# A change to a kernel

A Trainium2 kernel in Tile. Each change is traced through the code before it is run; then its result is given, and at the end why.

## The inputs

From the reference program:

~~~python
D_MODEL = 2048
BATCH = 1
SEQ = 256
DEPTH = 1
DEC_BATCH = 8
DEC_SEQ = 4
PAST_LEN = 2048
PAGE_SIZE = 128
N_META = 16
D_FF = 256 * ((8 * D_MODEL // 3 + 255) // 256)
W_POOL = D_MODEL // 2
W_SSM = D_MODEL // 2
POOL_WINDOWS = (2, 4, 8, 16)
N_POOL_GROUPS = len(POOL_WINDOWS)
POOL_GW = W_POOL // N_POOL_GROUPS
POOL_HIST = max(POOL_WINDOWS) - 1
SSM_GS = 16
N_SSM_GROUPS = W_SSM // SSM_GS
SSM_STATE = 64
W_IN = W_POOL + W_SSM + 2 * D_MODEL
RMS_EPS = 1e-6
kernel_name = "gated_pool_s5_macaron_decoder_step"
~~~

The reference program's inputs, by name, type and shape:

~~~text
x_prompt: float32 [1, 256, 2048]
x_sample: float32 [8, 4, 2048]
state_pool: float32 [1, 8, 15, 1024]
state_ssm_re: float32 [1, 8, 64, 64]
state_ssm_im: float32 [1, 8, 64, 64]
meta_tokens: float32 [16, 2048]
norm_ffn1: float32 [1, 2048]
ffn1_w_gate: float32 [1, 2048, 5632]
ffn1_w_up: float32 [1, 2048, 5632]
ffn1_w_down: float32 [1, 5632, 2048]
norm_mix: float32 [1, 2048]
w_in: float32 [1, 2048, 6144]
b_gate: float32 [1, 4096]
pool_w: float32 [1, 4, 256, 256]
pool_scale: float32 [1, 1024]
ssm_lambda_re: float32 [1, 64, 64]
ssm_lambda_im: float32 [1, 64, 64]
ssm_log_dt: float32 [1, 64]
ssm_b_re: float32 [1, 64, 64, 16]
ssm_b_im: float32 [1, 64, 64, 16]
ssm_c_re: float32 [1, 64, 16, 64]
ssm_c_im: float32 [1, 64, 16, 64]
ssm_d: float32 [1, 1024]
glu_w: float32 [1, 1024, 1024]
glu_b: float32 [1, 1024]
w_branch_a: float32 [1, 1024, 2048]
w_branch_b: float32 [1, 1024, 2048]
w_out: float32 [1, 2048, 2048]
norm_ffn2: float32 [1, 2048]
ffn2_w_gate: float32 [1, 2048, 5632]
ffn2_w_up: float32 [1, 2048, 5632]
ffn2_w_down: float32 [1, 5632, 2048]
final_norm: float32 [2048]
~~~

## The kernel

This version passes the check below. Parts that the changes do not touch are left out, as marked.

~~~python
import math
from contextlib import ExitStack
import concourse.bass as bass
import concourse.tile as tile
from concourse import mybir
from concourse.masks import make_identity
from concourse._compat import with_exitstack
F32 = mybir.dt.float32
F32R = mybir.dt.float32r
I32 = mybir.dt.int32
AF = mybir.ActivationFunctionType
ALU = mybir.AluOpType
PSUM = bass.MemoryType.PSUM
DRAM = bass.MemoryType.DRAM
P = 128
D = 2048
KD = D // P
DFF = 5632
NF = DFF // P
NMETA = 16
NPR = 256
NB = 8
NS = 4
NT = NMETA + NPR + NB * NS
NL = NT - NMETA
S0 = NMETA + NPR
EPS = 1e-6
FC = 4
KC = 4
AHEAD = 1
RAW = 4
SETRATE = 1.25
MIXRATE = 2.2
WP = 1024
KW = WP // P
HIST = 15
WINDOWS = (2, 4, 8, 16)
NJ = 32
JB = 2
# ... lines 40 to 45 stand in the diff
RSQRT_BITS = 1597463007.0 - 2147483648.0
TOK = [(0, 128), (128, 128), (256, 48)]
VROWS = {"norm_ffn1": (0, 16), "norm_mix": (16, 16), "norm_ffn2": (32, 16), "final_norm": (48, 16),
         "b_gate": (64, 32), "pool_scale": (96, 8), "ssm_d": (104, 8), "glu_b": (112, 8)}
def host_consts():
    import numpy as np
    c = np.zeros((P, NT + NTV + 2), np.float32)
    c[:, :NT] = 1.0
    c[:, 0] = 0.0
    c[:, S0:NT:NS] = 0.0
    c[:, NT:NT + 16] = np.arange(16)
    c[:, NT + 16:NT + NTV] = 16 * np.arange(NA)
    par = (np.arange(P) // 16) % 2
    c[:, NT + NTV] = par == 0
    c[:, NT + NTV + 1] = par == 1
    s = np.zeros((32, NT), np.float32)
    for b in range(NB):
        s[b, S0 + b * NS] = s[NB + b, S0 + b * NS] = 1.0
# ... lines 64 to 66 left out
def nm(g, s):
    g.uid += 1
    return f"{s}_{g.uid}"
def weight_order():
    def cols(name, c0, kd):
        return [(name, k0, KC, c0) for k0 in range(0, kd, KC)]
    def ffn_order(i):
        out = []
        down = lambda c: [(f"ffn{i}_w_down", c * FC, FC, q * 256) for q in range(8)]
        for p in range(NF // 2):
            out += cols(f"ffn{i}_w_gate", p * 256, KD) + cols(f"ffn{i}_w_up", p * 256, KD)
# ... lines 78 to 81 left out
    for p in range(KW // 2):
        out += cols("w_in", WP + p * 256, KD)
    for p in range(KW // 2):
        out += cols("w_in", p * 256, KD)
    out += [("pool_w", 0, 4, 0), ("pool_w", 4, 4, 0)]
    for p in range(KD // 2):
        out += cols("w_in", 2 * WP + p * 256, KD) + cols("w_branch_a", p * 256, KW)
    for p in range(KD // 2):
        out += cols("w_in", 2 * WP + D + p * 256, KD)
    for p in range(KW // 2):
        out += cols("glu_w", p * 256, KW)
    for p in range(KD // 2):
        out += cols("w_branch_b", p * 256, KW)
# ... lines 95 to 97 left out
class Weights:
# ... lines 99 to 103 left out
    def load(self):
# ... lines 105 to 107 left out
        name, k0, kk, c0 = self.order[i]
        if name == "pool_w":
            src = g.I[name][0].rearrange("g (k p) c -> p (g k) c", p=P)[:, k0:k0 + kk]
        else:
            src = g.I[name][0][k0 * P:(k0 + kk) * P, c0:c0 + 256].rearrange("(k p) c -> p k c", p=P)
        self.raw[i] = self.pool.tile([P, KC, 256], F32, tag="raw", name=nm(g, "raw"), bufs=RAW)
        g.nc.sync.dma_start(self.raw[i], src)
        self.loaded += 1
    def high(self):
        i = self.nhi
        if i < len(self.order):
            hi = self.pool.tile([P, KC, 256], F32R, tag="whi", name=nm(self.g, "whi"), bufs=AHEAD + 2)
            self.g.nc.scalar.copy(hi, self.raw[i])
            self.parts[i] = hi
            self.nhi += 1
    def low(self):
        i = self.nlo
        if i < len(self.order):
            raw, hi = self.raw.pop(i), self.parts[i]
            lo = self.pool.tile([P, KC, 256], F32R, tag="wlo", name=nm(self.g, "wlo"), bufs=AHEAD + 2)
# ... lines 128 to 130 left out
    def take(self, *key):
# ... lines 132 to 134 left out
        return self.parts.pop(i)
def setup(ctx, tc, I):
    g = Ctx()
    nc = tc.nc
    g.tc, g.nc, g.I = tc, nc, I
    g.uid = 0
    g.side, g.rate, g.owed, g.post, g.paused = None, 0, 0.0, [], False
    g.dram = ctx.enter_context(tc.tile_pool(name="dram", bufs=1, space=DRAM))
    g.const = ctx.enter_context(tc.tile_pool(name="const", bufs=1))
    g.w = Weights(g, ctx.enter_context(tc.tile_pool(name="wpool", bufs=2)))
    g.act = ctx.enter_context(tc.tile_pool(name="act", bufs=1))
    g.parts = {"X": (g.act, 2 * KD)}
    g.psum = ctx.enter_context(tc.tile_pool(name="psum", bufs=5, space=PSUM))
    g.psaux = ctx.enter_context(tc.tile_pool(name="psaux", bufs=3, space=PSUM))
    g.ident = g.const.tile([P, P], F32, name="ident")
    make_identity(nc, g.ident)
    g.ones = g.const.tile([P, P], F32, name="ones")
    nc.vector.memset(g.ones, 1.0)
    g.vec = g.const.tile([P, 120], F32, name="vec")
    g.hc = g.const.tile([P, NT + NTV + 2], F32, name="hc")
    g.isc = g.dram.tile([32, JB, NT], F32R, name="isc")
    return g
def load_vectors(g, pool):
    nc, I = g.nc, g.I
# ... lines 159 to 169 stand in the diff
def step(g):
    g.w.high()
    flush(g)
    g.w.low()
    g.w.load()
    g.owed += g.rate
    while g.owed >= 1.0:
        g.owed -= 1.0
        got = next(g.side, None) if g.side is not None else None
        if got is None:
            g.side = None
        if got == PAUSE:
            g.rate, g.owed, g.paused = 0, 0.0, True
def flush(g):
    post, g.post = g.post, []
    for f in post:
        f()
def drain(g):
    while g.side is not None:
        if next(g.side, None) is None:
            g.side = None
def mm3(g, ps, wh, wl, x, start, stop):
    mm = g.nc.tensor.matmul
    mm(ps, wh, x[0], start=start, stop=False)
    mm(ps, wh, x[1], start=False, stop=False)
    mm(ps, wl, x[0], start=False, stop=stop)
def bank(g, name, aux=False):
    return (g.psaux if aux else g.psum).tile([P, 512], F32, tag="ps", name=nm(g, name))
def part(g, which, n):
    pool, bufs = g.parts[which]
    return pool.tile([P, NT], F32R, tag=which, name=nm(g, which), bufs=bufs)[:, :n]
def split(g, src, n, which, scale=None):
    nc = g.nc
    hi, lo = part(g, which, n), part(g, which, n)
    if scale is None:
        nc.scalar.copy(hi, src)
        nc.vector.tensor_tensor(lo, src, hi.bitcast(F32), ALU.subtract)
    else:
        nc.scalar.activation(hi, src, AF.Copy, scale=scale)
        nc.vector.scalar_tensor_tensor(lo, src, scale, hi.bitcast(F32), ALU.mult, ALU.subtract)
    return hi, lo
def splits(g, srcs, n, which):
    nc = g.nc
    out = [(part(g, which, n), part(g, which, n)) for _ in srcs]
    for (hi, lo), src in zip(out, srcs):
        nc.scalar.copy(hi, src)
    for (hi, lo), src in zip(out, srcs):
        nc.vector.tensor_tensor(lo, src, hi.bitcast(F32), ALU.subtract)
    return out
class Norm:
    def __init__(self, g, gain, n, which):
        self.g, self.gain, self.n, self.which = g, gain, n, which
# ... lines 222 to 237 stand in the diff
    def square(self, xt):
        g, n, nc = self.g, self.n, self.g.nc
        if self.acc is None:
            self.acc = g.act.tile([P, NT], F32, tag="acc", name=nm(g, "acc"))[:, :n]
            nc.scalar.activation(self.acc, xt, AF.Square)
        else:
# ... lines 244 to 278 stand in the diff
                xn = pool.tile([P, NT], F32, tag="gs", name=nm(g, "xn"), bufs=2)[:, :n]
                nc.vector.scalar_tensor_tensor(xn, xt, vcol(g, self.gain, m), pr, ALU.mult, ALU.mult)
            if held is not None:
                nc.vector.tensor_tensor(held[1], held[2], held[0].bitcast(F32), ALU.subtract)
            if xt is not None:
# ... lines 284 to 300 stand in the diff
    nc, I = g.nc, g.I
# ... lines 302 to 325 stand in the diff
    for k0 in range(0, kd, KC):
        if before is not None:
            before(k0 // KC)
        wh, wl = g.w.take(name, k0, KC, c0)
        for kk in range(KC):
            k = k0 + kk
            for f in range(2):
                fs = slice(f * P, (f + 1) * P)
                mm3(g, ps[f], wh[:, kk, fs], wl[:, kk, fs], xs[k], k == 0, k == kd - 1)
        step(g)
    return ps
def ffn(g, pool, norm, i, hpart, done, before=None):
    nc, n = g.nc, norm.n
    h = []
    nchunk = NF // FC
# ... lines 341 to 346 stand in the diff
            for ps in pg:
                t = pool.tile([P, NT], F32, tag="gs", name=nm(g, "gs"), bufs=2)[:, :n]
                nc.vector.tensor_tensor(t, ps, norm.r, ALU.mult)
                nc.scalar.activation(t, t, AF.Silu)
                gs.append(t)
        g.post.append(gated)
        pu = proj(g, f"ffn{i}_w_up", p * 256, norm.x, n, KD)
        def upped():
            us = [pool.tile([P, NT], F32, tag="us", name=nm(g, "us"), bufs=2)[:, :n] for _ in range(2)]
            for f in range(2):
                nc.vector.tensor_tensor(us[f], pu[f], norm.r, ALU.mult)
            for f in range(2):
# ... lines 359 to 364 stand in the diff
    def down(c):
        for q in range(8):
            wh, wl = g.w.take(f"ffn{i}_w_down", c * FC, FC, q * 256)
            pss = []
            for dd in range(2):
                ds_ = slice(dd * P, (dd + 1) * P)
                ps = bank(g, "dn")[:, :n]
                for kk in range(FC):
                    mm3(g, ps, wh[:, kk, ds_], wl[:, kk, ds_], h[c * FC + kk], kk == 0, kk == FC - 1)
                pss.append(ps)
            def out(m=q * 2, pss=pss):
                for dd in range(2):
                    added(m + dd, pss[dd])
                if c == nchunk - 1:
                    done(m)
            step(g)
            g.post.append(out)
# ... lines 382 to 386 left out
def dexp(g, pool, dst, src):
    nc = g.nc
    shape = [P, NJ]
    a, n, q, rd = (pool.tile(shape, F32, tag=f"ex{i}", name=nm(g, "ex")) for i in range(4))
    ni = pool.tile(shape, I32, tag="exi", name=nm(g, "exi"))
    nc.vector.tensor_scalar(a, src, -100.0, 89.0, ALU.max, ALU.min)
# ... lines 393 to 402 left out
    nc.vector.tensor_tensor(dst, q, ni.bitcast(F32), ALU.mult)
def ssm_setup(g):
    nc, I, tc = g.nc, g.I, g.tc
    V = nc.vector
    tt, ts_, stt = V.tensor_tensor, V.tensor_scalar, V.scalar_tensor_tensor
    C = g.const
    g.rdec = C.tile([P, NJ], F32, name="rdec")
    g.clhs = [C.tile([P, NJ, 32], F32, name=f"clhs{i}") for i in range(3)]
    g.esc = [g.dram.tile([P, 3, JB, NT], F32, name=f"esc{b}") for b in range(NJ // JB)]
    g.bsc = [g.dram.tile([P, 3 * JB, P], F32R, name=f"bsc{b}") for b in range(NJ // JB)]
    tv = g.hc[:, NT:NT + NTV]
    with ExitStack() as cs_:
        sp = cs_.enter_context(tc.tile_pool(name="ssmset", bufs=1))
        T = lambda name, shape, **k: sp.tile(shape, F32, name=nm(g, name), tag=name, **k)
        pr = T("pr", [96, P])
# ... lines 418 to 421 left out
        for _ in range(3):
            yield 1
        V.tensor_copy(pr[64:96].rearrange("j (a p) -> j a p", a=2), ld[64:96].unsqueeze(2).to_broadcast([32, 2, 64]))
        ps = bank(g, "pt", aux=True)
# ... lines 426 to 429 left out
        dt, th, f, fh = T("dt", [P, NJ]), T("th", [P, NJ]), T("f", [P, NJ]), T("fh", [P, NJ])
# ... lines 431 to 444 left out
        lbr, lbi, cr, ci, dn, t0 = (T(f"l{i}", [P, NJ]) for i in range(6))
        nr = T("nr", [P, NJ])
        yield 1
        c1 = ExitStack()
        sp = c1.enter_context(tc.tile_pool(name="ssmtab", bufs=1))
        T = lambda name, shape, **k: sp.tile(shape, F32, name=nm(g, name), tag=name, **k)
# ... lines 451 to 501 left out
        for b in range(NJ // JB):
            ee = T("ee", [P, 3, JB, NT], bufs=2)
            e0 = T("e0", [P, JB, NT])
            t2 = T("e1", [P, JB, NT])
# ... lines 506 to 542 left out
        sp = cs_.enter_context(tc.tile_pool(name="ssmmat", bufs=1))
        T = lambda name, shape, **k: sp.tile(shape, F32, name=nm(g, name), tag=name, **k)
        h0 = [T(f"h0{i}", [P, NB, NJ]) for i in range(2)]
        for i, name in enumerate(("state_ssm_re", "state_ssm_im")):
            src = I[name][0].rearrange("b (j a) p -> (b j) (a p)", a=2)
# ... lines 548 to 570 left out
        SB = [P, NJ, 16]
        bb = [T(f"bb{i}", SB) for i in range(2)]
        for i, name in enumerate(("ssm_b_re", "ssm_b_im")):
            nc.gpsimd.dma_start(bb[i], I[name][0].rearrange("(j a) p c -> (a p) j c", a=2))
        bc = lambda t: t.unsqueeze(2).to_broadcast(SB)
        m1, m2 = T("q0", SB), T("q1", SB)
        bx = [T(f"q{i + 2}", SB) for i in range(3)]
# ... lines 578 to 587 left out
        cs = [T(f"cs{i}", [P, 8, 64]) for i in range(3)]
        for i, name in enumerate(("ssm_c_im", "ssm_c_re")):
            nc.gpsimd.dma_start(cs[2 - i], I[name][0].rearrange("(i g) c p -> (g c) i p", i=8))
        tt(cs[0], cs[1], cs[2], ALU.subtract)
        yield 1
        cx = [T(f"cx{i}", [P, 8, 2, 64]) for i in range(3)]
        for i in range(3):
            for a in range(2):
                ts_(cx[i][:, :, a], cs[i], g.hc[:, NT + NTV + a:NT + NTV + a + 1], None, ALU.mult)
                yield 1
        G = 4
        bds = {}
        def spread(h, i):
            if i == 0:
                bds[h] = T("bd", [P, G, 3, P], bufs=2)
                nc.gpsimd.memset(bds[h], 0.0)
            hj = slice(h * G, (h + 1) * G)
            bv = bds[h][:, :, i, :96].rearrange("p j (r a c) -> p j r a c", r=3, a=2)
            for a in range(2):
                for r in range(3):
                    nc.scalar.copy(bv[a * 64:(a + 1) * 64, :, r, a], bx[i][a * 64:(a + 1) * 64, hj])
            for r in range(2):
                nc.scalar.copy(bds[h][:, :, i, 96 + r * NB:96 + (r + 1) * NB], ah[i][:, :, hj].rearrange("p b j -> p j b"))
        def turned(h, q, jj, bl):
            ps = bank(g, "bt", aux=True)
            for i in range(3):
                nc.tensor.transpose(ps[:, i * P:(i + 1) * P], bds[h][:, q * JB + jj, i], g.ident)
# ... lines 615 to 621 stand in the diff
                    yield 1
            if h >= 1:
                for q in range(G // JB):
                    bl = sp.tile([P, 3 * JB, P], F32R, name=nm(g, "bl"), tag="bl", bufs=2)
                    for jj in range(JB):
# ... lines 627 to 639 stand in the diff
                for ii in range(4):
                    nc.tensor.transpose(ps[:, ii * P:(ii + 1) * P], cx[i][:, q * 4 + ii].rearrange("p a s -> p (a s)"), g.ident)
                nc.scalar.activation(g.clhs[i][:, q * 16:(q + 1) * 16].rearrange("p j c -> p (j c)"), ps,
                                     AF.Copy, scale=-1.0 if i == 1 else 1.0)
                yield 1
class Scan:
    def __init__(self, g, sp, usc, stk):
        self.g, self.sp, self.usc, self.up = g, sp, usc, stk
        self.st = g.mix.tile([P, 2, NB + 1, NJ], F32, name="states")
        self.stk = [sp.tile([P, JB, NT], F32R, name=f"stk{i}") for i in range(2)]
        for t in self.stk:
            g.nc.gpsimd.dma_start(t[96:], g.isc)
        self.sparts = []
        self.yps = {}
    def tile(self, name, bufs):
        return self.sp.tile([P, JB, NT], F32, tag=name, name=nm(self.g, name), bufs=bufs)
    def load(self, sb):
        g, sp, nc = self.g, self.sp, self.g.nc
        i, half = divmod(sb, 4 // JB)
        ee = sp.tile([P, 3, JB, NT], F32, tag="ee", name=nm(g, "ee"), bufs=2)
        bl = sp.tile([P, 3 * JB, P], F32R, tag="bl", name=nm(g, "bl"), bufs=1)
        nc.gpsimd.dma_start(self.stk[sb % 2][:96], self.up[i][half * JB:(half + 1) * JB].rearrange("j r t -> r j t"))
        nc.gpsimd.dma_start(bl, g.bsc[sb])
        nc.gpsimd.dma_start(ee, g.esc[sb])
        if half == 0:
            self.u = sp.tile([P, NL], F32, tag="u", name=nm(g, "u"), bufs=2)
            nc.gpsimd.dma_start(self.u, self.usc[i])
        return dict(ee=ee, bl=bl, bu={}, u=self.u)
    def into(self, sb, s, k):
        ri, jj = ((2, 0), (2, 1), (1, 0), (1, 1), (0, 0), (0, 1))[k]
        if jj == 0:
            s["bu"][ri] = self.tile("bu", BUFS)
        ps = bank(self.g, "bu", aux=True)[:, :NT]
        self.g.nc.tensor.matmul(ps, s["bl"][:, jj * 3 + ri], self.stk[sb % 2][:, jj], start=True, stop=True)
        self.g.nc.scalar.copy(s["bu"][ri][:, jj], ps)
    def outof(self, sb, s):
        g = self.g
        i, half = divmod(sb, 4 // JB)
        if half == 0:
            self.yps[i] = bank(g, "yps", aux=True)[:, :NL]
        for jj in range(JB):
            o = (half * JB + jj) * 32
            for k, h in enumerate((2, 1, 0)):
                g.nc.tensor.matmul(self.yps[i][o:o + 32], g.clhs[h][:, sb * JB + jj], s["k"][h][:, jj, NMETA:],
                                   start=k == 0, stop=k == 2)
    def act(self, i, u):
        g, nc = self.g, self.g.nc
        y = g.act.tile([P, NT], F32, tag="acc", name=nm(g, "gy"))[:, :NL]
# ... lines 688 to 692 left out
        nc.scalar.activation(w, w, AF.Sigmoid, scale=2.0 * 0.044715 * math.sqrt(2.0 / math.pi))
# ... lines 694 to 699 left out
        tt = nc.vector.tensor_tensor
# ... lines 701 to 707 left out
        for jj in range(JB):
# ... lines 709 to 730 left out
    def run(self):
        nb = NJ // JB
# ... lines 733 to 739 left out
        for sb in range(nb):
# ... lines 741 to 743 left out
            for n, row in enumerate(rows):
                row()
                if nxt is not None and 5 <= n < 11:
                    self.into(sb + 1, nxt, n - 5)
                if prev is not None and n == 3:
                    self.outof(sb - 1, prev)
                    if sb % (4 // JB) == 0:
                        acts = self.act((sb - 1) // (4 // JB), prev["u"])
                yield 1
                if acts is not None and n >= 6 and next(acts, None) is None:
# ... lines 754 to 758 left out
    def store(self, O, sp):
        g, nc = self.g, self.g.nc
        for ri in range(2):
            src = self.st[:, ri].rearrange("p k j -> p (k j)")
            sm = O[6 + ri][0].rearrange("b (j a) p -> (b j) (a p)", a=2)
            pm = O[4 + ri][0, 0].rearrange("(j a) p -> j (a p)", a=2)
            for c0, cn, dst in ((0, NJ, pm), (NJ, P, sm[0:P]), (NJ + P, P, sm[P:2 * P])):
                ps = bank(g, "so", aux=True)
                nc.tensor.transpose(ps[:cn, :P], src[:, c0:c0 + cn], g.ident)
                so = sp.tile([P, P], F32, tag="so", name=nm(g, "so"), bufs=2)
                nc.scalar.copy(so[:cn], ps[:cn, :P])
                nc.gpsimd.dma_start(dst, so[:cn])
                yield 1
class Pool:
    def __init__(self, g, O):
# ... lines 774 to 803 stand in the diff
            tt(s2[:, 2 * k - 1:S0], s[:, 2 * k - 1:S0], s[:, k - 1:S0 - k], ALU.add)
            tt(e2[:, :, 2 * k - 1:], es[:, :, 2 * k - 1:], es[:, :, k - 1:LE - k], ALU.add)
            s, es, k, a = s2, e2, 2 * k, a ^ 1
# ... lines 807 to 822 stand in the diff
    gsc = [g.dram.tile([P, NL], F32, name=f"gsc{m}") for m in range(KD)]
    usc, stks, merged = [], [], []
    Z = lambda: g.act.tile([P, NT], F32, tag="sq", name=nm(g, "z"), bufs=2)[:, :NL]
    def u_in(i, ps):
        u = Z_(i)
        nc.scalar.copy(u, ps[:, NMETA:])
        hi, lo = uparts[i % 2]
        nc.scalar.copy(hi, ps)
        nc.vector.tensor_tensor(lo, ps, hi.bitcast(F32), ALU.subtract)
        uk = g.dram.tile([P, NL], F32, name=nm(g, "usc"))
        nc.sync.dma_start(uk, u)
        stk = g.dram.tile([4, 96, NT], F32R, name=nm(g, "stk"))
        for k, x in enumerate((hi, lo, hi)):
            nc.gpsimd.dma_start(stk[:, k * 32:(k + 1) * 32], x)
        usc.append(uk)
        stks.append(stk)
    Z_ = lambda i: Z()
    def gate(ps, c):
        z = Z()
        nc.scalar.activation(z, ps, AF.Sigmoid, bias=vcol(g, "b_gate", c))
        return z
    with ExitStack() as cm:
        g.mix = cm.enter_context(g.tc.tile_pool(name="mix", bufs=1))
        with ExitStack() as cs:
            sp = cs.enter_context(g.tc.tile_pool(name="scan", bufs=1))
            scan = Scan(g, sp, usc, stks)
# ... lines 849 to 865 stand in the diff
                if q % 2 == 0:
                    wh, wl = g.w.take("pool_w", 2 * q, 4, 0)
                for f in range(2):
                    ps = bank(g, "pw")[:, :NL]
                    for k in range(2):
                        fs = slice(f * P, (f + 1) * P)
                        kk = 2 * (q % 2) + k
                        mm3(g, ps, wh[:, kk, fs], wl[:, kk, fs], dparts[2 * q + k], k == 0, k == 1)
                    g.post.append(lambda i=2 * q + f, ps=ps: aparts.append(
                        split(g, ps, NL, "Y", vcol(g, "pool_scale", i))))
                if q % 2:
                    step(g)
            for p in range(KD // 2):
                pg = proj(g, "w_in", 2 * WP + p * 256, live, NL, KD)
                z = []
                g.post.append(lambda: z.extend(gate(pg[f], 2 * p + f) for f in range(2)))
                pa = proj(g, "w_branch_a", p * 256, aparts, NL, KW)
# ... lines 883 to 886 left out
                g.post.append(gated)
            for p in range(KD // 2):
                pg = proj(g, "w_in", 2 * WP + D + p * 256, live, NL, KD)
                def gated(p=p, pg=pg):
                    for f in range(2):
                        nc.sync.dma_start(gsc[2 * p + f], gate(pg[f], KD + 2 * p + f))
                g.post.append(gated)
            flush(g)
            drain(g)
        mixb = cm.enter_context(g.tc.tile_pool(name="mixb", bufs=1))
        g.side, g.rate = scan.store(O, mixb), 0.5
        s2 = []
        for p in range(KW // 2):
            ps = proj(g, "glu_w", p * 256, scan.sparts, NL, KW)
            def glu(p=p, ps=ps):
                z, y = [Z() for _ in range(2)], [mixb.tile([P, NL], F32, tag="y", name=nm(g, "y"), bufs=2) for _ in range(2)]
                for f in range(2):
                    m = 2 * p + f
                    hi, lo = scan.sparts[m]
                    nc.scalar.activation(z[f], ps[f], AF.Sigmoid, bias=vcol(g, "glu_b", m))
# ... lines 907 to 909 left out
                s2.extend(splits(g, y, NL, "Y"))
            g.post.append(glu)
        for p in range(KD // 2):
            T = lambda name: mixb.tile([P, NL], F32, tag=name, name=nm(g, name), bufs=4)
            zm = []
            for f in range(2):
                z, ma = T("zb"), T("ma")
                nc.gpsimd.dma_start(z, gsc[2 * p + f])
                nc.gpsimd.dma_start(ma, msc[2 * p + f])
                zm.append((z, ma))
            ps = proj(g, "w_branch_b", p * 256, s2, NL, KW)
            def merge(ps=ps, zm=zm):
                for f, (z, ma) in enumerate(zm):
                    nc.vector.tensor_tensor(z, ps[f], z, ALU.mult)
                    nc.vector.tensor_tensor(z, z, ma, ALU.add)
                merged.extend(splits(g, [z for z, _ in zm], NL, "X"))
            g.post.append(merge)
        flush(g)
    return merged
# ... lines 929 to 975 stand in the diff
    g = setup(ctx, tc, I)
    nc = g.nc
    n1 = Norm(g, "norm_ffn1", NT, "X")
    n2 = Norm(g, "norm_mix", NT, "X")
    xsc = [g.dram.tile([P, NL], F32, name=f"xsc{m}") for m in range(KD)]
    with ExitStack() as c1:
        xpool = c1.enter_context(tc.tile_pool(name="xp1", bufs=1))
        fpool = c1.enter_context(tc.tile_pool(name="ffn1", bufs=1))
        g.parts["H"] = (fpool, 4 * FC)
# ... lines 985 to 995 stand in the diff
        g.w.load()
        def before(c):
            if c == 0:
                fetch(2)
# ... lines 1000 to 1026 stand in the diff
        n3 = Norm(g, "norm_ffn2", NL, "Y")
        g.x = [xpool.tile([P, NT], F32, tag="x", name=f"xx{m}", bufs=KD) for m in range(KD)]
        for m in range(KD):
            nc.gpsimd.dma_start(g.x[m][:, NMETA:], xsc[m])
        for p in range(KD // 2):
            ps = proj(g, "w_out", p * 256, merged, NL, KD)
            def out(p=p, ps=ps):
                xs = [g.x[2 * p + f][:, NMETA:] for f in range(2)]
                for f in range(2):
                    nc.vector.tensor_tensor(xs[f], ps[f], xs[f], ALU.add)
                n3.add(xs)
            g.post.append(out)
        done, close = final(g, c2, O)
        ffn(g, fpool, n3, 2, "X", done)
        flush(g)
        flush(g)
        close()
INS = ["x_prompt", "x_sample", "state_pool", "state_ssm_re", "state_ssm_im", "meta_tokens",
       "norm_ffn1", "ffn1_w_gate", "ffn1_w_up", "ffn1_w_down", "norm_mix", "w_in", "b_gate", "pool_w",
       "pool_scale", "ssm_lambda_re", "ssm_lambda_im", "ssm_log_dt", "ssm_b_re", "ssm_b_im", "ssm_c_re",
       "ssm_c_im", "ssm_d", "glu_w", "glu_b", "w_branch_a", "w_branch_b", "w_out", "norm_ffn2",
       "ffn2_w_gate", "ffn2_w_up", "ffn2_w_down", "final_norm"]
OUTS = [(1, NPR, D), (NB, NS, D), (1, 1, HIST, WP), (1, NB, HIST, WP),
        (1, 1, 64, 64), (1, 1, 64, 64), (1, NB, 64, 64), (1, NB, 64, 64)]
def kernel(**inputs):
# ... lines 1052 to 1057 left out
    I = {n: nc.dram_tensor(f"in_{n}", a.shape, mybir.dt.from_np(a.dtype), kind="ExternalInput").ap()
         for n, a in arrays.items()}
    O = [nc.dram_tensor(f"out_{i}", s, F32, kind="ExternalOutput").ap() for i, s in enumerate(OUTS)]
    with tile.TileContext(nc) as tc, ExitStack() as ctx:
        body(ctx, tc, I, O)
    r = run_bass_kernel_spmd(nc, [{f"in_{n}": a for n, a in arrays.items()}], core_ids=[0])
    return tuple(r.results[0][f"out_{i}"] for i in range(len(OUTS)))
~~~

## The check

Each version is built for the chip and then run in the instruction-level simulator with its race detector on. The run must end, and the outputs must be finite and agree with the reference within bounds. A version can fail by a data race, a semaphore race, a deadlock, NaN or inf, wrong values, a read of memory that it has not written, or a refusal by the build. The simulator fills memory that was never written with NaN and refuses most reads of bytes that still belong to an earlier tile. Tile gives a tile its slot at its first write; tiles of one tag take their slots in the order in which the code first writes them, while other ready work may be reordered; a deadlock over slots is found when the kernel is built.

## Change 1, to the kernel above

~~~diff
--- before.py
+++ after.py
@@ -40,6 +40,8 @@
 NA = S0 // 16
 NTV = 16 + NA
 PAUSE = 2
+FILL = 3
+LAG = 6
 BUFS = 6
 KUFS = 6
 MAGIC = 12582912.0
@@ -159,11 +161,13 @@
     vr = pool.tile([P, P], F32, name="vr")
     for name, (r0, n) in VROWS.items():
         src = I[name] if name == "final_norm" else I[name][0]
-        nc.scalar.dma_start(vr[r0:r0 + n], src.rearrange("(k p) -> k p", p=P))
-    ps = bank(g, "vt", aux=True)
-    nc.tensor.transpose(ps[:, :120], vr[:120], g.ident[:120, :120])
-    nc.vector.tensor_copy(g.vec, ps[:, :120])
+        nc.gpsimd.dma_start(vr[r0:r0 + n], src.rearrange("(k p) -> k p", p=P))
     nc.gpsimd.dma_start(g.hc, I["consts"])
+    def turn(r0, n):
+        ps = bank(g, "vt", aux=True)
+        nc.tensor.transpose(ps[:, :n], vr[:n], g.ident[:n, :n])
+        nc.vector.tensor_copy(g.vec[:, r0:n], ps[:, r0:n])
+    return turn
 def vcol(g, name, i):
     c = VROWS[name][0] + i
     return g.vec[:, c:c + 1]
@@ -222,16 +226,18 @@
         self.x = []
         self.acc = None
         self.sqs = []
-        self.r = None
-    def add(self, xts, add=None):
+        self.ss = self.r = None
+        self.toks = [(0, P), (P, P), (n - P, P)]
+    def add(self, xts, squares=True):
         g, n, nc = self.g, self.n, self.g.nc
         new = [(part(g, self.which, n), part(g, self.which, n)) for _ in xts]
         gain = [vcol(g, self.gain, len(self.x) + i) for i in range(len(xts))]
         for (hi, lo), xt, c in zip(new, xts, gain):
             nc.scalar.activation(hi, xt, AF.Copy, scale=c)
-        self.summed(add)
-        for xt in xts:
-            self.square(xt)
+        if squares:
+            self.summed()
+            for xt in xts:
+                self.square(xt)
         for (hi, lo), xt, c in zip(new, xts, gain):
             nc.vector.scalar_tensor_tensor(lo, xt, c, hi.bitcast(F32), ALU.mult, ALU.subtract)
         self.x.extend(new)
@@ -244,35 +250,40 @@
             sq = g.act.tile([P, NT], F32, tag="sq", name=nm(g, "sq"), bufs=2)[:, :n]
             nc.scalar.activation(sq, xt, AF.Square)
             self.sqs.append(sq)
-    def summed(self, add=None):
+    def summed(self):
         for sq in self.sqs:
-            (add or self.g.nc.vector.tensor_tensor)(self.acc, self.acc, sq, ALU.add)
+            self.g.nc.vector.tensor_tensor(self.acc, self.acc, sq, ALU.add)
         self.sqs.clear()
-    def toks(self):
-        return [(0, P), (P, P), (self.n - P, P)]
-    def inverse(self, meanwhile=None):
+    def inverse(self):
         g, nc = self.g, self.g.nc
-        self.summed()
-        ps = bank(g, "ss", aux=True)
-        for i, (t0, tn) in enumerate(self.toks()):
-            nc.tensor.matmul(ps[:, 2 * i:2 * i + 2], self.acc[:, t0:t0 + tn], g.ones[:, :2], start=True, stop=True)
         y = g.act.tile([P, 3], F32, tag="rt", name=nm(g, "rt"))
-        rsqrt(g, y, ps[:, 0:6:2], [P, 3])
-        dg = g.act.tile([P, 3, P], F32, tag="dg", name=nm(g, "dg"))
-        nc.vector.tensor_tensor(dg, g.ident.unsqueeze(1).to_broadcast([P, 3, P]),
-                                y.unsqueeze(2).to_broadcast([P, 3, P]), ALU.mult)
-        if meanwhile is not None:
-            meanwhile()
+        if self.ss is None:
+            self.summed()
+            ps = bank(g, "ss", aux=True)
+            for i, (t0, tn) in enumerate(self.toks):
+                nc.tensor.matmul(ps[:, 2 * i:2 * i + 2], self.acc[:, t0:t0 + tn], g.ones[:, :2], start=True, stop=True)
+            rsqrt(g, y, ps[:, 0:6:2], [P, 3])
+        else:
+            nc.vector.tensor_reduce(y, self.ss, mybir.AxisListType.X, ALU.add)
+            rsqrt(g, y, y, [P, 3])
+        return y
+    def begin(self):
+        g = self.g
+        y = self.inverse()
+        self.dg = g.act.tile([P, 3, P], F32, tag="dg", name=nm(g, "dg"))
+        g.nc.vector.tensor_tensor(self.dg, g.ident.unsqueeze(1).to_broadcast([P, 3, P]),
+                                  y.unsqueeze(2).to_broadcast([P, 3, P]), ALU.mult)
+    def spread(self):
+        g = self.g
         pr = bank(g, "rb", aux=True)
-        for i, (t0, tn) in enumerate(self.toks()):
-            nc.tensor.matmul(pr[:, t0:t0 + tn], g.ones, dg[:, i], start=True, stop=True)
+        for i, (t0, tn) in enumerate(self.toks):
+            g.nc.tensor.matmul(pr[:, t0:t0 + tn], g.ones, self.dg[:, i, :tn], start=True, stop=True)
         return pr[:, :self.n]
     def finish(self):
         self.r = self.g.act.tile([P, NT], F32, tag="rs_y", name=nm(self.g, "rs_y"), bufs=1)[:, :self.n]
-        self.g.nc.vector.tensor_copy(self.r, self.inverse())
-    def scaled(self, xts, pool, meanwhile):
+        self.g.nc.vector.tensor_copy(self.r, self.spread())
+    def scaled(self, xts, pool, pr):
         g, n, nc = self.g, self.n, self.g.nc
-        pr = self.inverse(meanwhile)
         held = None
         for m, xt in enumerate(list(xts) + [None]):
             if xt is not None:
@@ -284,17 +295,18 @@
                 held = part(g, self.which, n), part(g, self.which, n), xn
                 nc.scalar.copy(held[0], xn)
                 self.x.append(held[:2])
+                yield 1
 def rsqrt(g, y, src, shape):
     V = g.nc.vector
-    v, t = (g.act.tile(shape, F32, tag=f"rv{i}", name=nm(g, "rv")) for i in range(2))
+    v, h, t = (g.act.tile(shape, F32, tag=f"rv{i}", name=nm(g, "rv")) for i in range(3))
     q = g.act.tile(shape, I32, tag="rq", name=nm(g, "rq"))
     V.tensor_scalar(v, src, 1.0 / D, EPS, ALU.mult, ALU.add)
+    V.tensor_scalar(h, src, 0.5 / D, 0.5 * EPS, ALU.mult, ALU.add)
     V.tensor_scalar(q, v.bitcast(I32), -0.5, RSQRT_BITS, ALU.mult, ALU.add)
-    V.tensor_scalar(v, v, 0.5, None, ALU.mult)
     cur = q.bitcast(F32)
     for _ in range(3):
         V.tensor_tensor(t, cur, cur, ALU.mult)
-        V.tensor_tensor(t, t, v, ALU.mult)
+        V.tensor_tensor(t, t, h, ALU.mult)
         V.scalar_tensor_tensor(y, t, 1.5, cur, ALU.subtract, ALU.mult)
         cur = y
 def load_x(g, tp, norm):
@@ -302,24 +314,37 @@
     xp = I["x_prompt"][0]
     xs = I["x_sample"].rearrange("b s d -> (b s) d")
     Q = KC * P
+    NQ = D // Q
     tks = []
+    norm.ss = tp.tile([P, 3, NQ], F32, name="ss")
+    nc.vector.memset(norm.ss, 1.0)
+    norm.toks = [(NMETA, P), (NMETA + P, P), (S0, NB * NS)]
+    rest = NB * NS + NMETA
     def fetch(c):
         cs = slice(c * Q, (c + 1) * Q)
         tk = [tp.tile([P, Q], F32, tag=f"tok{i}", name=nm(g, "tok"), bufs=2) for i in range(3)]
-        nc.sync.dma_start(tk[0][0:NMETA], I["meta_tokens"][:, cs])
-        nc.sync.dma_start(tk[0][NMETA:P], xp[0:P - NMETA, cs])
-        nc.sync.dma_start(tk[1], xp[P - NMETA:2 * P - NMETA, cs])
-        nc.sync.dma_start(tk[2][0:NMETA], xp[2 * P - NMETA:NPR, cs])
-        nc.sync.dma_start(tk[2][NMETA:48], xs[:, cs])
+        nc.sync.dma_start(tk[0], xp[0:P, cs])
+        nc.sync.dma_start(tk[1], xp[P:2 * P, cs])
+        nc.sync.dma_start(tk[2][:NB * NS], xs[:, cs])
+        nc.sync.dma_start(tk[2][NB * NS:rest], I["meta_tokens"][:, cs])
         tks.append(tk)
     def turn(c):
+        tk = tks[c]
+        place = [(tk[0], 0, P, NMETA), (tk[1], 0, P, NMETA + P), (tk[2], 0, NB * NS, S0),
+                 (tk[2], NB * NS, NMETA, 0)]
+        pss = []
         for f in range(KC):
-            m = c * KC + f
-            ps = bank(g, "tx", aux=True)
-            for i, (t0, tn) in enumerate(TOK):
-                nc.tensor.transpose(ps[:, t0:t0 + tn], tks[c][i][:tn, f * P:(f + 1) * P], g.ident[:tn, :tn])
-            norm.add([ps[:, :NT]], nc.gpsimd.tensor_tensor)
-            nc.vector.tensor_copy(g.x[m], ps[:, :NT])
+            ps = bank(g, "tx", aux=f % 4 != 3)
+            for t, r0, rn, c0 in place:
+                nc.tensor.transpose(ps[:, c0:c0 + rn], t[r0:r0 + rn, f * P:(f + 1) * P],
+                                    g.ident[r0:r0 + rn, r0:r0 + rn])
+            pss.append(ps[:, :NT])
+            norm.add([pss[f]], False)
+            nc.vector.tensor_copy(g.x[c * KC + f], pss[f])
+        for i, t in enumerate(tk):
+            tn = P if i < 2 else rest
+            sq = tp.tile([P, Q], F32, tag="sqt", name=nm(g, "sqt"), bufs=1)
+            nc.scalar.activation(sq[:tn], t[:tn], AF.Square, accum_out=norm.ss[:tn, i, c:c + 1])
     return fetch, turn
 def proj(g, name, c0, xs, n, kd, before=None):
     ps = [bank(g, "pj")[:, :n] for _ in range(2)]
@@ -341,6 +366,8 @@
     def gate_up(p):
         gs = []
         pg = proj(g, f"ffn{i}_w_gate", p * 256, norm.x, n, KD, before if p == 0 else None)
+        if p == 0:
+            norm.begin()
         def gated():
             if norm.r is None:
                 norm.finish()
@@ -359,6 +386,8 @@
                 nc.vector.tensor_tensor(us[f], us[f], gs[f], ALU.mult)
             h.extend(splits(g, us, n, hpart))
         g.post.append(upped)
+        if p == 0 and before is not None:
+            g.started()
     def added(m, ps):
         xm = g.x[m][:, NT - n:]
         nc.vector.scalar_tensor_tensor(xm, ps, 0.5, xm, ALU.mult, ALU.add)
@@ -615,7 +644,15 @@
             b3 = bl[:, jj * 3:jj * 3 + 3].rearrange("p i s -> p (i s)")
             nc.scalar.copy(b3, ps[:, :3 * P])
             tt(b3[64:96 + NB], ps[64:96 + NB, :3 * P], b3[64:96 + NB].bitcast(F32), ALU.subtract)
+        ind = T("ind", [32, NT])
+        nc.gpsimd.dma_start(ind, I["starts"])
+        indr = sp.tile([32, JB, NT], F32R, name="indr")
         for h in range(NJ // G + 1):
+            if h == NJ // G:
+                for jj in range(JB):
+                    nc.vector.tensor_copy(indr[:, jj], ind)
+                nc.gpsimd.dma_start(g.isc, indr)
+                yield PAUSE
             if h < NJ // G:
                 for i in range(3):
                     spread(h, i)
@@ -627,13 +664,6 @@
                         turned(h - 1, q, jj, bl)
                         yield 1
                     nc.gpsimd.dma_start(g.bsc[(h - 1) * (G // JB) + q], bl)
-        ind = T("ind", [32, NT])
-        nc.gpsimd.dma_start(ind, I["starts"])
-        indr = sp.tile([32, JB, NT], F32R, name="indr")
-        for jj in range(JB):
-            nc.vector.tensor_copy(indr[:, jj], ind)
-        nc.gpsimd.dma_start(g.isc, indr)
-        yield PAUSE
         for i in range(3):
             for q in range(2):
                 ps = bank(g, "ct", aux=True)
@@ -774,30 +804,37 @@
         self.g, self.O = g, O
         pool, bufs = g.parts["Y"]
         T = lambda: pool.tile([P, NT], F32, tag="Y", name=nm(g, "pt"), bufs=bufs)
-        self.u, self.d = T(), T()
+        self.u, self.d = [T(), T()], T()
         self.s = [T(), T()]
         LE = HIST + NS
         cut = lambda t, k: t[:, k * NB * LE:(k + 1) * NB * LE].rearrange("p (b t) -> p b t", t=LE)
         t1, t2 = T(), T()
-        self.e, self.f = cut(t1, 0), [cut(t1, 1), cut(t2, 0)]
+        self.e, self.f = [cut(t1, 0), cut(t1, 1)], [cut(t2, 0), cut(t2, 1)]
         self.LE = LE
-        self.hist = {}
-    def fetch(self, i):
+    def fetch(self, p):
         g = self.g
-        h = g.mix.tile([NB * HIST, P], F32, tag="hist", name=nm(g, "hist"), bufs=2)
-        g.nc.gpsimd.dma_start(h, g.I["state_pool"][0].rearrange("b t w -> (b t) w")[:, i * P:(i + 1) * P])
-        self.hist[i] = h
-    def tile(self, i, ps):
-        g, nc, O = self.g, self.g.nc, self.O
-        tt, stt = nc.vector.tensor_tensor, nc.vector.scalar_tensor_tensor
-        w = WINDOWS[i // 2]
-        u, d, LE = self.u, self.d[:, :NL], self.LE
+        self.hist = g.mix.tile([NB * HIST, 2 * P], F32, tag="hist", name=nm(g, "hist"), bufs=1)
+        src = g.I["state_pool"][0].rearrange("b t w -> (b t) w")
+        g.nc.gpsimd.dma_start(self.hist, src[:, p * 2 * P:(p + 1) * 2 * P])
+    def turn(self, p):
+        g, n = self.g, NB * HIST
         th = bank(g, "ph", aux=True)
-        nc.tensor.transpose(th[:, :NB * HIST], self.hist.pop(i), g.ident[:NB * HIST, :NB * HIST])
-        nc.scalar.copy(u, ps)
-        e = self.e
-        nc.scalar.copy(e[:, :, :HIST], th[:, :NB * HIST].rearrange("p (b t) -> p b t", t=HIST))
-        nc.scalar.copy(e[:, :, HIST:], ps[:, S0:].rearrange("p (b s) -> p b s", s=NS))
+        for f in range(2):
+            g.nc.tensor.transpose(th[:, f * n:(f + 1) * n], self.hist[:, f * P:(f + 1) * P], g.ident[:n, :n])
+        for f in range(2):
+            g.nc.scalar.copy(self.e[f][:, :, :HIST], th[:, f * n:(f + 1) * n].rearrange("p (b t) -> p b t", t=HIST))
+    def tiles(self, p, pss, out):
+        g, nc = self.g, self.g.nc
+        for u, e, ps in zip(self.u, self.e, pss):
+            nc.scalar.copy(u, ps)
+            nc.scalar.copy(e[:, :, HIST:], ps[:, S0:].rearrange("p (b s) -> p b s", s=NS))
+        for f in range(2):
+            out.append(self.means(WINDOWS[p], self.u[f], self.e[f]))
+        g.post.append(lambda: self.keep(p))
+    def means(self, w, u, e):
+        g, LE = self.g, self.LE
+        tt, stt = g.nc.vector.tensor_tensor, g.nc.vector.scalar_tensor_tensor
+        d = self.d[:, :NL]
         s, es, k, a = u, e, 1, 0
         while k < w:
             s2, e2 = self.s[a], self.f[a]
@@ -807,16 +844,19 @@
         stt(d[:, :NPR], s[:, NMETA:S0], 1.0 / w, u[:, NMETA:S0], ALU.mult, ALU.subtract)
         stt(d[:, NPR:].rearrange("p (b s) -> p b s", s=NS), es[:, :, HIST:], 1.0 / w, e[:, :, HIST:],
             ALU.mult, ALU.subtract)
+        return split(g, d, NL, "Y")
+    def keep(self, p):
+        g, nc, O = self.g, self.g.nc, self.O
+        nt = NT - (S0 - HIST)
         tp = bank(g, "po", aux=True)
-        nt = NT - (S0 - HIST)
-        nc.tensor.transpose(tp[:nt, :P], u[:, S0 - HIST:], g.ident)
-        up = g.mix.tile([nt, P], F32, tag="up", name=nm(g, "up"), bufs=2)
-        nc.scalar.copy(up, tp[:nt, :P])
-        cs = slice(i * P, (i + 1) * P)
+        for f in range(2):
+            nc.tensor.transpose(tp[:nt, f * P:(f + 1) * P], self.u[f][:, S0 - HIST:], g.ident)
+        up = g.mix.tile([nt, 2 * P], F32, tag="up", name=nm(g, "up"), bufs=1)
+        nc.scalar.copy(up, tp[:nt, :2 * P])
+        cs = slice(p * 2 * P, (p + 1) * 2 * P)
         nc.gpsimd.dma_start(O[2][0, 0, :, cs], up[:HIST])
         nc.gpsimd.dma_start(O[3][0, :, HIST - NS:, cs], up[HIST:])
-        return split(g, d, NL, "Y")
-def mixer(g, norm, O):
+def mixer(g, norm, O, ps0):
     nc = g.nc
     live = [(a[:, NMETA:], b[:, NMETA:]) for a, b in norm.x]
     msc = [g.dram.tile([P, NL], F32, name=f"msc{m}") for m in range(KD)]
@@ -849,17 +889,16 @@
             pool = Pool(g, O)
             uparts = [(part(g, "Y", NT), part(g, "Y", NT)) for _ in range(2)]
             for p in range(KW // 2):
-                ps = proj(g, "w_in", WP + p * 256, norm.x, NT, KD)
+                ps = proj(g, "w_in", WP + p * 256, norm.x, NT, KD) if p else ps0
                 g.post += [lambda i=2 * p + f, q=ps[f]: u_in(i, q) for f in range(2)]
                 if p == 0:
                     g.side, g.rate = scan.run(), MIXRATE
-                    g.owed = -2 * MIXRATE
+                    g.owed = -LAG * MIXRATE
             dparts, aparts = [], []
             for p in range(KW // 2):
-                for f in range(2):
-                    pool.fetch(2 * p + f)
-                ps = proj(g, "w_in", p * 256, norm.x, NT, KD)
-                g.post += [lambda i=2 * p + f, q=ps[f]: dparts.append(pool.tile(i, q)) for f in range(2)]
+                pool.fetch(p)
+                ps = proj(g, "w_in", p * 256, norm.x, NT, KD, lambda c, p=p: pool.turn(p) if c == 3 else None)
+                g.post.append(lambda p=p, ps=ps: pool.tiles(p, ps, dparts))
             flush(g)
             nc.gpsimd.dma_start(O[3][0, :, :HIST - NS], g.I["state_pool"][0, :, NS:])
             for q in range(4):
@@ -929,47 +968,50 @@
 def final(g, ctx, O):
     nc = g.nc
     yp = ctx.enter_context(g.tc.tile_pool(name="yout", bufs=1))
-    toks = ((0, P), (P, P), (2 * P, NB * NS))
-    ys = [yp.tile([tn, D], F32, name=f"y{i}") for i, (t0, tn) in enumerate(toks)]
     norm = Norm(g, "final_norm", NL, "Y")
+    toks = norm.toks
+    ys = [yp.tile([P, D], F32, name=f"y{i}") for i in range(3)]
     held = []
     def turn(m, four):
+        pss = []
         for i, (t0, tn) in enumerate(toks):
             ps = bank(g, "ty", aux=True)
             for q in range(4):
-                nc.tensor.transpose(ps[:tn, q * P:(q + 1) * P], four[q][:, t0:t0 + tn], g.ident)
-            eng = nc.scalar.copy if i == 0 else nc.vector.tensor_copy
-            eng(ys[i][:, m * P:(m + 4) * P], ps[:tn])
+                nc.tensor.transpose(ps[:, q * P:(q + 1) * P], four[q][:, t0:t0 + tn], g.ident)
+            pss.append(ps)
+        return pss
+    def keep(m, four):
+        for i, ps in enumerate(turn(m, four)):
+            eng = nc.vector.tensor_copy if i == 1 else nc.scalar.copy
+            eng(ys[i][:, m * P:(m + 4) * P], ps)
     def done(m):
         norm.summed()
         for k in (m, m + 1):
-            xm = g.x[k][:, NMETA:]
-            norm.square(xm)
+            norm.square(g.x[k][:, NMETA:])
+        for k in (m, m + 1):
             xg = yp.tile([P, NL], F32, tag="xg", name=nm(g, "xg"), bufs=8)
-            nc.scalar.activation(xg, xm, AF.Copy, scale=vcol(g, "final_norm", k))
+            nc.scalar.activation(xg, g.x[k][:, NMETA:], AF.Copy, scale=vcol(g, "final_norm", k))
             held.append(xg)
-        if m % 4 == 2:
-            g.post.append(lambda four=list(held): turn(m - 2, four))
+        if m % 4 == 2 and m < KD - 2:
+            g.post.append(lambda four=list(held): keep(m - 2, four))
             held.clear()
     def close():
         norm.summed()
-        ss = yp.tile([P, 3], F32, name="ssq")
-        nc.vector.memset(ss, 1.0)
-        ps = bank(g, "ssq", aux=True)
-        for i, (t0, tn) in enumerate(toks):
-            nc.tensor.matmul(ps[:tn, 2 * i:2 * i + 2], norm.acc[:, t0:t0 + tn], g.ones[:, :2], start=True, stop=True)
-            nc.vector.tensor_copy(ss[:tn, i:i + 1], ps[:tn, 2 * i:2 * i + 1])
-        r = yp.tile([P, 3], F32, name="fr")
-        rsqrt(g, r, ss, [P, 3])
+        r = norm.inverse()
+        pss = turn(KD - 4, held)
+        c1 = (KD - 4) * P
+        cut = NPR + NB * NS - 2 * P
         dst = (O[0][0, 0:P], O[0][0, P:2 * P], O[1].rearrange("b s d -> (b s) d"))
-        for i, (t0, tn) in enumerate(toks):
-            for q in range(2):
-                y = ys[i][:, q * 1024:(q + 1) * 1024]
-                if q == 0:
-                    nc.vector.tensor_scalar(y, y, r[:tn, i:i + 1], None, ALU.mult)
+        own = (0, 0, P - cut)
+        scale = ((nc.vector, 0), (nc.scalar, 1), (nc.vector, 2))
+        for eng, i in scale:
+            for y, src, cols in ((ys[i][:, :c1], ys[i][:, :c1], slice(0, c1)),
+                                 (ys[i][:, c1:], pss[i], slice(c1, D))):
+                if eng is nc.vector:
+                    nc.vector.tensor_scalar(y, src, r[:, i:i + 1], None, ALU.mult)
                 else:
-                    nc.scalar.activation(y, y, AF.Copy, scale=r[:tn, i:i + 1])
-                nc.sync.dma_start(dst[i][:, q * 1024:(q + 1) * 1024], y)
+                    nc.scalar.activation(y, src, AF.Copy, scale=r[:, i:i + 1])
+                (nc.sync if i != 1 else nc.scalar).dma_start(dst[i][:, cols], y[own[i]:])
     return done, close
 def body(ctx, tc, I, O):
     ctx.enter_context(tc.manual_schedule())
@@ -985,11 +1027,14 @@
         g.x = [xpool.tile([P, NT], F32, tag="x", name=f"x{m}", bufs=KD) for m in range(KD)]
         ct = ExitStack()
         tp = ct.enter_context(tc.tile_pool(name="tok", bufs=1))
-        load_vectors(g, tp)
+        warm = tp.tile([P, 1], F32, name="warm")
+        nc.scalar.activation(warm, g.ones[:, :1], AF.Silu)
         fetch, turn = load_x(g, tp, n1)
         fetch(0)
         g.w.load()
         fetch(1)
+        vturn = load_vectors(g, tp)
+        vturn(0, 16)
         turn(0)
         g.w.high()
         g.w.low()
@@ -1000,27 +1045,37 @@
                 g.w.load()
                 fetch(3)
                 g.w.load()
+                turn(1)
                 g.w.high()
                 g.w.low()
-            if c + 1 < 4:
+            elif c + 1 < 4:
                 turn(c + 1)
             if c == 3:
-                ct.close()
-                g.side, g.rate = ssm_setup(g), SETRATE
+                vturn(16, 120)
+        def started():
+            ct.close()
+            g.side, g.rate = ssm_setup(g), SETRATE
         def done(m):
             n2.summed()
             for k in (m, m + 1):
                 n2.square(g.x[k])
                 nc.gpsimd.dma_start(xsc[k], g.x[k][:, NMETA:])
+        g.started = started
         ffn(g, fpool, n1, 1, "H", done, before)
         flush(g)
         g.rate = 0
         while not g.paused and next(g.side) != PAUSE:
             pass
-        n2.scaled(g.x, fpool, lambda: drain(g))
+        for _ in range(FILL):
+            next(g.side)
+        n2.begin()
+        drain(g)
+        pr = n2.spread()
+        more = n2.scaled(g.x, fpool, pr)
+        ps0 = proj(g, "w_in", WP, n2.x, NT, KD, lambda c: [next(more, None) for _ in range(2 * KC if c == 0 else KC)])
     ypool = ctx.enter_context(tc.tile_pool(name="acty", bufs=1))
     g.parts["Y"] = (ypool, 2 * KD)
-    merged = mixer(g, n2, O)
+    merged = mixer(g, n2, O, ps0)
     with ExitStack() as c2:
         xpool = c2.enter_context(tc.tile_pool(name="xp2", bufs=1))
         fpool = c2.enter_context(tc.tile_pool(name="ffn2", bufs=1))
~~~

### Trace

1. Inventory of the diff, in order.
   - Constants FILL=3 and LAG=6 are added.
   - `load_vectors` moves its DMAs to gpsimd and returns `turn(r0, n)`, which writes `g.vec[:, r0:n]`.
   - `Norm` gains `ss`, an attribute `toks`, and a `begin`/`spread` pair that replaces one `inverse`. `scaled` becomes a generator. `rsqrt` gains a third tile, tag `rv2`.
   - `load_x` reorders tokens: x rows in `tk[0]` and `tk[1]`; 32 sample rows then 16 meta rows in `tk[2]`. Squares go through `accum_out` into `norm.ss`.
   - `ffn` calls `norm.begin()` after the first gate projection and `g.started()` after the first up projection.
   - In `ssm_setup`, the `isc` write and PAUSE move before the last four `turned` calls.
   - `Pool` works on pairs: `hist` and `up` are twice as wide with bufs=1, and `keep` is posted one flush later.
   - `mixer` takes `ps0`.
   - `final` uses 128-row token tiles with overlap.
   - `body` calls `before`, `started`, the FILL steps and `proj` in the new order.

2. Vectors. `vturn(0, 16)` writes columns 0..15 of `g.vec`, which hold `norm_ffn1`. Only `n1.add` needs them before `vturn(16, 120)` at c == 3. That second call transposes `vr[:120]` and copies columns 16..119. Later readers such as `norm_mix` come after it. Every VROWS row from 0 to 119 is filled. Closed.

3. Token layout. In `turn`, `place` sends `tk[0]` to columns 16..143, `tk[1]` to 144..271, `tk[2][0:32]` to 272..303 and `tk[2][32:48]` to 0..15. Together that is all 304 columns, so `ps[:, :NT]` is fully written before `norm.add` and the copy to `g.x`. Four banks are used: three from `psaux` and one from the five of `psum`, beside two for the open projection. Slots suffice.

4. Row tiles in that bank. The third transpose has 32 rows starting at partition 0, and the fourth has 16 rows starting at partition 32. They use different row groups and write one bank back to back. The Trainium skill's PSUM page says writes from different row tiles into one bank × quadrant may not coincide and that software must keep them apart. No printed line puts a wait between the two. Whether the detector reports this pair cannot be settled from the code, so it stays a possible hazard.

5. Statistics of n1. `norm.ss` is memset to 1.0, then `accum_out=norm.ss[:tn, i, c:c + 1]` is written for c = 0..3 with tn = 128, 128, 48. `turn(3)` runs in `before(2)`. `begin` follows the whole projection, so all four columns exist. `tensor_reduce` of [P,3,4] gives y [P,3]. The inverse for sample row r sits at y[r, 2], r = 0..31, and for meta row r at y[32+r, 2]. `ss` lives in `tp`, which closes in `started`, after `begin`. Closed.

6. `rsqrt(g, y, y, ...)` has src and result in one tile. Both reads of src, into `v` and `h`, come before the first write of y in the loop. Closed.

7. Does `spread` for n1 cover what its caller reads? The lines are `for i, (t0, tn) in enumerate(self.toks): ... matmul(pr[:, t0:t0 + tn], g.ones, self.dg[:, i, :tn], ...)` and `return pr[:, :self.n]`. `load_x` set `norm.toks = [(NMETA, P), (NMETA + P, P), (S0, NB * NS)]`.
   - i=0 writes 16..143.
   - i=1 writes 144..271.
   - i=2 writes 272..303 from `dg[:, 2, :32]`.

   Columns 0..15 are never written. The meta diagonal entries sit at `dg[:, 2, 32:48]`, which no matmul takes.

8. Is anything else writing them? `pr` is a fresh `bank(g, "rb", aux=True)`, and both `begin` and `spread` are printed whole. `finish` does `tensor_copy(self.r, self.spread())` with n = 304, so VectorE reads `pr[:, 0:304]` including 0..15. `gated` calls `finish` in the first flush of ffn1's up projection, because `norm.r is None`. The bank's slot was used before by "tx" tiles, so columns 0..15 hold bytes of an earlier tile. That is a refused read, on every schedule.

9. Do the default `toks` have the same gap? For n2 they are (0,128),(128,128),(176,128), covering 0..303. For n3 and the final norm, n=288 gives 0..287. Both are complete, and the overlaps are rewritten with equal values. The gap belongs to n1 alone.

10. `scaled` as a generator. At c=0 eight `next` calls give eight hi parts and lo parts 0..6, while k=0..3 are needed. c=1 gives 12 entries and c=2 gives 16, with lo up to 14. At c=3 the first `next` writes lo 15 and the generator ends; `None` defaults absorb the rest. Every k is ready before its matmul.

11. PAUSE and FILL. After PAUSE there remain four `turned` yields and six `ct` yields. Three `next` calls cannot exhaust that, and `drain` finishes it before `spread`. `isc` is written before `Scan` reads it.

12. Pool pairs. `tiles(p)` runs in the first flush of projection p+1, and `turn(p+1)` comes at c == 3, after `means(p)` has read `e`. `keep(p)` runs one flush later, while `u` is rewritten only by `tiles(p+1)`. After p=3, `keep(3)` runs at the q=1 step. The `hist` slot frees after `turn(p)`, before `fetch(p+1)`. The "Y" tag grows by one tile; its full sum depends partly on left-out lines.

13. `final`. The third tile holds columns 160..287, `own` = 96, and `y[96:]` gives the 32 sample rows. `r` for i=2 uses the same window. Slices `[:, :c1]` and `[:, c1:]` cover all of D. Three banks held in `pss` match the three of `psaux`; `inverse` took its bank earlier and released it after `rsqrt`.

14. Weighing. The row-tile pair of step 4 comes earlier in time but only may be reported. The read in step 8 is certain: sixteen PSUM columns of `pr` have no writer in that tile and are copied into `norm.r`. The forecast is that the run stops there, on a read of bytes this tile never wrote.

Verdict before the run: it reads memory that it has not written, or goes out of bounds (chance of passing: 3 in 100).

### Result

The version failed with a data race.

~~~text
PsumBankConflict: PSUM bank conflict (core 0): PE WRITE(tx_9_158) and the earlier PE WRITE(tx_9_158) both use PSUM bank 7, partitions 0-31, and nothing orders them: the earlier instruction is PE instruction #4 and engine PE is only synchronized with PE instructions through #0. PSUM collision: two Tensor Engine matmuls from different row tiles (stationary operands at SBUF partitions 0 and 32, tiling mode 32x128) write the same PSUM bank quadrant (partitions 0-127 and 0-127) without ordering. The PE array runs different row tiles of one tiling mode concurrently; on trn2 this is NRT error 1004 (PSUM_COLLISION) at 4 or more fp32 columns per matmul and silently wrong sums at 1-2 columns.
Prior Instruction I-161 :  PE Matmult wait:S[DMAHW2_49]>=16 out=[dt.float32@tx_9_158_set+272:[[512, 128], [1, 32]]] in=[dt.float32@ident_74_set:[[128, 32], [1, 32]], dt.float32@tok_3_131_set:[[512, 32], [1, 128]]] start_tensor_calc=True stop_tensor_calc=True is_transpose=True tile_size=(32, 128) tile_position=(0, 0)  update:S[PE_49]++1
Current Instruction I-162 :  PE Matmult wait:S[DMAHW3_49]>=16 out=[dt.float32@tx_9_158_set:[[512, 128], [1, 16]]] in=[dt.float32@ident_74_set+4128:[[128, 16], [1, 16]], dt.float32@tok_3_131_set+16384:[[512, 16], [1, 128]]] start_tensor_calc=True stop_tensor_calc=True is_transpose=True tile_size=(32, 128) tile_position=(32, 0)  update:S[PE_49]++1
~~~

## Trying a fix

Step 4 found it: tx_9_158 takes I-161 from partition 0 and I-162 from partition 32, unordered, in bank 7. A repair needs every transpose to start at partition 0. The uncovered columns 0..15 of steps 7 and 8 need a fourth matmul in spread.

~~~diff
--- before.py
+++ after.py
@@ -279,4 +279,6 @@
         for i, (t0, tn) in enumerate(self.toks):
             g.nc.tensor.matmul(pr[:, t0:t0 + tn], g.ones, self.dg[:, i, :tn], start=True, stop=True)
+        if self.ss is not None:
+            g.nc.tensor.matmul(pr[:, :NMETA], g.ones, self.dg[:, 2, NB * NS:NB * NS + NMETA], start=True, stop=True)
         return pr[:, :self.n]
     def finish(self):
@@ -331,13 +333,13 @@
     def turn(c):
         tk = tks[c]
-        place = [(tk[0], 0, P, NMETA), (tk[1], 0, P, NMETA + P), (tk[2], 0, NB * NS, S0),
-                 (tk[2], NB * NS, NMETA, 0)]
+        base = NB * NS
+        place = [(tk[0], P, base + NMETA), (tk[1], P, base + NMETA + P), (tk[2], rest, base + S0),
+                 (tk[2], rest, 0)]
         pss = []
         for f in range(KC):
             ps = bank(g, "tx", aux=f % 4 != 3)
-            for t, r0, rn, c0 in place:
-                nc.tensor.transpose(ps[:, c0:c0 + rn], t[r0:r0 + rn, f * P:(f + 1) * P],
-                                    g.ident[r0:r0 + rn, r0:r0 + rn])
-            pss.append(ps[:, :NT])
+            for t, rn, c0 in place:
+                nc.tensor.transpose(ps[:, c0:c0 + rn], t[:rn, f * P:(f + 1) * P], g.ident[:rn, :rn])
+            pss.append(ps[:, base:base + NT])
             norm.add([pss[f]], False)
             nc.vector.tensor_copy(g.x[c * KC + f], pss[f])
~~~

Both transposes of tk[2] now take 48 rows from partition 0. With the view starting at column 32, meta rows land at view columns 0..15 and sample rows at 272..303. Columns up to 351 fit the 512 of the bank. The added matmul fills columns 0..15 of the norm bank from dg[:, 2, 32:48]. The extra transpose columns outside the view are never read. Later Pool and final code has not yet run and is the main risk. Chance of passing: 77 in 100.

The patched version passed the check.

The pass bears out both hunks together; the `spread` hunk was not run without the other, and no chip ran the version. The patch cures the fault and keeps the token order, at the cost of 48 unread PSUM columns per bank. The first try's "A repair needs every transpose to start at partition 0" is too strong: a separate bank for the fourth transpose would also part the row tiles. "need a fourth matmul" is too strong too: a token order that covers all 304 columns would serve.

## Why change 1 failed

The rule comes from the message and from the Trainium skill's PSUM page: different row tiles of one tiling mode must not write one bank × quadrant at the same time, and software must keep them apart. Disjoint columns and PE queue order do not help. Before the change `tks[c][i][:tn, ...]` with `g.ident[:tn, :tn]` started each transpose at partition 0. A chip would be harmed too: that page measured error 1004 at 4 or more fp32 columns, and these writes have 32 and 16.

The trace in hindsight. Step 4 reached the exact pair and then set it aside: "Whether the detector reports this pair cannot be settled from the code, so it stays a possible hazard". Step 14 ranked it below step 8 for that reason. Its forecast that the run stops at the read of step 8, and the verdict drawn from it, were therefore false. The printed code has the two transposes adjacent on one queue, with start rows 0 and `NB * NS` = 32, one `ps` and more than 4 columns each, and the PSUM page the step cited gives a measured error for that case. It is also met in the first trip of `turn(0)`, long before `finish` calls `spread`.

The second fault named, in steps 7 and 8, follows from the code, but the failing run stopped before it, so no run shows it. The patched version does not have it: the added matmul writes `pr[:, :NMETA]` from `self.dg[:, 2, NB * NS:NB * NS + NMETA]`, whose diagonal holds the inverses of the meta rows.

To carry over. When a change splits a transpose or matmul by input rows, compare the start partitions of the input operands of instructions that write one PSUM bank × quadrant: in one tiling mode of 32 rows, starts of 0 and 32 on adjacent TensorE instructions are two row tiles, and queue order does not separate them. Rank such a pair by where it first occurs in the program.
